# A change to a kernel

A Trainium2 kernel in Tile. Each change is traced through the code before it is run; then its result is given, and at the end why.

## The inputs

From the reference program:

~~~python
D_MODEL = 1024
BATCH = 1
SEQ = 256
DEPTH = 2
GRID_W = 64
CTX_LEN = 256
N_FOURIER_GROUPS = 4
FOURIER_GROUP = 128
FOURIER_WIDTH = N_FOURIER_GROUPS * FOURIER_GROUP
N_Q_HEADS = 8
N_KV_HEADS = 2
HEAD_DIM = 64
GROUP = N_Q_HEADS // N_KV_HEADS
ATTN_WIDTH = N_Q_HEADS * HEAD_DIM
KV_WIDTH = N_KV_HEADS * HEAD_DIM
WINDOW = 128
BLOCK = 128
ROPE_BASE = 10000.0
OFF_Q = FOURIER_WIDTH
OFF_K = OFF_Q + ATTN_WIDTH
OFF_V = OFF_K + KV_WIDTH
OFF_G = OFF_V + KV_WIDTH
IN_WIDTH = OFF_G + 2 * D_MODEL
D_FF_DENSE = 2816
N_EXPERTS = 8
TOP_K = 2
D_FF_EXPERT = 3584
N_DENSE = (DEPTH + 1) // 2
N_MOE = DEPTH // 2
N_MOD = 6
EPS = 1e-6
NEG = -1e30
kernel_name = "hybrid_fourier_swa_moe_dit"
_drawn_inputs = setup_inputs
def setup_inputs(seed: int = 0) -> dict:
    key = jax.random.key(seed)
    ks = jax.random.split(key, 21)
    f32 = jnp.float32
    nrm = lambda k, shp, s: jax.random.normal(k, shp, f32) * s
    D = D_MODEL
    return {
        "x": nrm(ks[0], (BATCH, SEQ, D), 1.0),
        "c": nrm(ks[1], (BATCH, D), 1.0),
        "ctx": nrm(ks[2], (BATCH, CTX_LEN, D), 1.0),
        "c_ctx": nrm(ks[3], (D,), 1.0),
        "w_mod": nrm(ks[4], (DEPTH, D, N_MOD * D), 0.5 * D ** -0.5),
        "b_mod": nrm(ks[5], (DEPTH, N_MOD * D), 0.02),
        "norm1_g": 1.0 + nrm(ks[6], (DEPTH, D), 0.02),
        "norm2_g": 1.0 + nrm(ks[7], (DEPTH, D), 0.02),
        "w_in": nrm(ks[8], (DEPTH, D, IN_WIDTH), D ** -0.5),
        "sink": nrm(ks[9], (DEPTH, N_Q_HEADS), 0.5),
        "w_fourier": nrm(ks[10], (DEPTH, FOURIER_WIDTH, D), FOURIER_WIDTH ** -0.5),
        "w_attn": nrm(ks[11], (DEPTH, ATTN_WIDTH, D), ATTN_WIDTH ** -0.5),
        "w_out": nrm(ks[12], (DEPTH, D, D), D ** -0.5),
        "w_gate_d": nrm(ks[13], (N_DENSE, D, D_FF_DENSE), D ** -0.5),
        "w_up_d": nrm(ks[14], (N_DENSE, D, D_FF_DENSE), D ** -0.5),
        "w_down_d": nrm(ks[15], (N_DENSE, D_FF_DENSE, D), D_FF_DENSE ** -0.5),
        "w_router": nrm(ks[16], (N_MOE, D, N_EXPERTS), D ** -0.5),
        "w_gate_e": nrm(ks[17], (N_MOE, N_EXPERTS, D, D_FF_EXPERT), D ** -0.5),
        "w_up_e": nrm(ks[18], (N_MOE, N_EXPERTS, D, D_FF_EXPERT), D ** -0.5),
        "w_down_e": nrm(ks[19], (N_MOE, N_EXPERTS, D_FF_EXPERT, D), D_FF_EXPERT ** -0.5),
        "final_g": 1.0 + nrm(ks[20], (D,), 0.02),
    }
def setup_inputs(seed=0):
    import zlib
    import numpy as np
    out = dict(_drawn_inputs(seed))
    spreads = {}
    factors = {'ctx': 2.942, 'norm1_g': 5.73, 'norm2_g': 4.626, 'sink': 8.0, 'final_g': 2.944}
    for name, (base, spread) in spreads.items():
        noise = np.random.default_rng([zlib.crc32(name.encode()), seed]).standard_normal(out[name].shape)
        drawn = base * np.exp(spread * noise) if base else spread * noise
        out[name] = __import__('jax').numpy.asarray(drawn.astype(out[name].dtype))
    for name, factor in factors.items():
        out[name] = (out[name] * factor).astype(out[name].dtype)
    return out
~~~

## The kernel

This version passes the check below. Parts that the changes do not touch are left out, as marked.

~~~python
# ... lines 1 to 5 stand in the diff
from concourse import mybir
from concourse._compat import with_exitstack
from concourse.masks import make_identity
F32 = mybir.dt.float32
F32R = mybir.dt.float32r
I32 = mybir.dt.int32
AF = mybir.ActivationFunctionType
OP = mybir.AluOpType
AX = mybir.AxisListType
PSUM = bass.MemoryType.PSUM
D = 1024
KC = D // 128
TL = 256
TC = 256
T2 = TL + TC
GRID_W = 64
# ... lines 22 to 25 left out
OFF_Q = 512
OFF_K = 1024
OFF_V = 1152
OFF_G = 1280
IN_W = 3328
FF_D = 2816
NE = 8
# ... lines 33 to 35 left out
NEG = -1e30
ROPE_BASE = 10000.0
def shape_tables():
    f = np.float32
    p = np.arange(128)
    tok = np.arange(TL)
    dd = p % HD
    inv = (f(ROPE_BASE) ** (-(np.arange(16, dtype=f)) / f(16))).astype(f)
    pos = np.where((dd // 32 == 0)[:, None], (tok // GRID_W)[None, :], (tok % GRID_W)[None, :]).astype(f)
    ang = (pos * inv[dd % 16][:, None]).astype(f).astype(np.float64)
# ... lines 46 to 48 left out
    ct = 2 * np.pi * ((np.arange(TL)[:, None] * np.arange(TL)[None, :]) % TL) / TL
    norm = 1.0 / np.sqrt(TL * 128.0)
    ctab = (np.cos(ct) * norm).reshape(2, 128, TL).transpose(1, 0, 2).reshape(128, 512)
    stab = (-np.sin(ct) * norm).reshape(2, 128, TL).transpose(1, 0, 2).reshape(128, 512)
    return np.concatenate(
        [ck, sk, np.cos(cc), np.sin(cc), ctab, stab], axis=1).astype(f)
PACE = ({"attn": 0.75, "mod": 0.3}, {"attn": 0.36, "mod": 0.65})
# ... lines 56 to 61 stand in the diff
def hybrid_kernel(ctx, tc, x, c, ctx_in, c_ctx, w_mod, b_mod, norm1_g, norm2_g, w_in, sink, w_fourier,
                  w_attn, w_out, w_gate_d, w_up_d, w_down_d, w_router, w_gate_e, w_up_e, w_down_e,
                  final_g, tabs, out, dbg=None):
    nc = tc.nc
    V, A, P_, G, S = nc.vector, nc.scalar, nc.tensor, nc.gpsimd, nc.sync
    dbg = dbg or {}
    def dump(name, ap):
        if name in dbg:
            S.dma_start(dbg[name], ap)
    const = ctx.enter_context(tc.tile_pool(name="const", bufs=1))
    rawp = ctx.enter_context(tc.tile_pool(name="raw", bufs=2))
    rA = ctx.enter_context(tc.tile_pool(name="rA", bufs=4))
    hlp = ctx.enter_context(tc.tile_pool(name="hl", bufs=3))
    ctx.enter_context(tc.manual_schedule())
    A_st = ExitStack()
# ... lines 77 to 81 left out
    def step(q):
        while bgq[q]:
            try:
                next(bgq[q][0])
                return True
            except StopIteration:
                bgq[q].pop(0)
# ... lines 89 to 100 left out
    def need(l, unit):
        while done.get((l, unit)) is None and step("mod"):
            pass
    class Stream:
        def __init__(self, units, hlp, look, raw_ahead):
            self.units, self.hlp, self.look = units, hlp, look
            self.slots = itertools.repeat((rawp, "raw"))
            self.raw, self.limb = {}, {}
# ... lines 109 to 117 left out
        def load(self):
            if self.loaded == len(self.units):
                return
            n, parts = self.units[self.loaded]
            pool, tag = next(self.slots)
            t = pool.tile([128, 8, 256], F32, name="raw", tag=tag)
            k0 = 0
            for ap, nk in parts:
                S.dma_start(t[:, k0:k0 + nk, :], ap)
                k0 += nk
            self.raw[self.loaded] = t
            self.loaded += 1
# ... lines 130 to 137 left out
                self.highs = self.hlp.tile([128, 2, 8, 128], F32R, name="wh", tag="wh", bufs=3)
# ... lines 139 to 142 left out
        def low(self):
# ... lines 144 to 148 left out
                self.lows = self.hlp.tile([128, 2, 8, 128], F32R, name="wl", tag="wl", bufs=2)
            lo = self.lows[:, k]
# ... lines 151 to 160 left out
        def take(self):
            while self.split_n <= self.next:
                self.split()
            if self.split_n == self.next + 1:
                self.low()
            r = self.limb.pop(self.next)
            self.next += 1
            return r
    def wcols(w, off_rows, n, c0, width):
        return ap_of(w, off_rows * width + c0, [[width, 128], [128 * width, n], [1, 256]])
    def mm3(stream, ps, wh, wl, ks, acts, start=True, stop=True):
        n = len(ks)
        for i, k in enumerate(ks):
            ah, al = acts[i]
# ... lines 175 to 185 left out
    ones = const.tile([128, 128], F32, name="ones")
# ... lines 187 to 207 left out
    def adaln_units(ps_pool, todo, raw_at, nraw, acc_at, nacc, queue, rows=None, may=None):
        total, first, nv0 = sum(t[2] for t in todo), todo[0], todo[0][2]
# ... lines 210 to 250 left out
        def load(i):
            l, u, nv = todo[i // 8]
            r = raw_at(i)
            queue.dma_start(r, ap_of(w_mod, l * D * NMOD * D + (i % 8) * NMOD * D + u * 512,
                                 [[KC * NMOD * D, 128], [1, 512]]))
            return r
# ... lines 257 to 291 left out
    def make_rstd(src, t0, nt):
        sl = slice(t0, t0 + nt)
# ... lines 294 to 302 left out
        ps = ps_pool.tile([128, 2], F32, name="pst", tag="t", bufs=NT_)
# ... lines 304 to 307 left out
    class Norm:
# ... lines 309 to 321 left out
        def a(self, ch, v):
            if ch >= KC:
                return
            sl = slice(v * 256, (v + 1) * 256)
# ... lines 326 to 335 left out
        def chunk(self, ch, v):
# ... lines 337 to 340 left out
            sl = slice(v * 256, (v + 1) * 256)
# ... lines 342 to 349 left out
    def two(n, nk, acts):
        w = [stream.take(), stream.take()]
        ps = [psA.tile([128, 512], F32, name="psp", tag="mm", bufs=3) for _ in range(2)]
        for k in range(nk):
            ah, al = acts(k)
# ... lines 355 to 363 left out
    def tail(nk, acts, done_with, hooks):
        w = [stream.take() for _ in range(3)]
        ps = [psA.tile([128, 512], F32, name="psp", tag="mm", bufs=3) for _ in range(3)]
        n = 0
        for v in range(2):
            sl = slice(v * 256, (v + 1) * 256)
            for i, (wh, wl) in enumerate(w):
                for k in range(nk):
                    ah, al = acts(k)
# ... lines 373 to 381 left out
    def pair(stream, psA, hh, hl, norm=None, hooks={}):
        w = [stream.take(), stream.take()]
        ps = [psA.tile([128, 512], F32, name="psp", tag="mm", bufs=3) for _ in range(2)]
        for v in range(2) if norm else (None,):
            sl = slice(v * 256, (v + 1) * 256) if norm else slice(0, T2)
# ... lines 387 to 400 left out
    def attention(l, nt, sb, ps_pool, QS, QS_at, KK, VV, o_out, prog, xp):
# ... lines 402 to 407 left out
        def scores(i):
# ... lines 409 to 417 left out
            if t < 2:
                o = (1 - t) * 128
                P_.matmul(ps[:, o:o + 128], ident_r, masks[:, t, :], start=False, stop=False,
                          skip_group_check=True)
# ... lines 422 to 443 left out
        def flip(i):
# ... lines 445 to 449 left out
            hi, lo = PT[j, t]
# ... lines 451 to 457 left out
        def values(j, t):
            k0, k1 = keys(t)
            nk = (k1 - k0) // 128
            hi, lo = PT.pop((j, t))
# ... lines 462 to 517 left out
    def fourier_second(abs_, g, ps_pool, f_out):
        for s, ab in enumerate(abs_):
# ... lines 520 to 524 left out
            sl = slice(s * 256, (s + 1) * 256)
            A.activation(f_out[:, 0, g, sl], ps, AF.Copy)
            V.tensor_tensor(f_out[:, 1, g, sl], ps, f_out[:, 0, g, sl].bitcast(F32), op=OP.subtract)
    def mixer_units(l):
        base = l * D * IN_W
# ... lines 530 to 533 left out
        us = [win(OFF_K)] + [win(c0) for c0 in ((0, OFF_Q) if l else (OFF_Q, 0))] + [win(256)]
# ... lines 535 to 545 left out
    def dense_units():
        us = []
# ... lines 548 to 568 left out
        def __init__(self, nm, pool=rA, tag="half", n=T2):
# ... lines 570 to 576 left out
    psA = psA_st.enter_context(tc.tile_pool(name="psA", bufs=2, space=PSUM))
    with ExitStack() as st:
        ld = st.enter_context(tc.tile_pool(name="ld", bufs=1))
# ... lines 580 to 597 left out
        def limbs(c, i, eng):
            h = ld.tile([128, 4, 256], F32R, name="mh", tag="mh", bufs=4)
            lo = ld.tile([128, 4, 256], F32R, name="ml", tag="ml", bufs=4)
# ... lines 601 to 681 left out
        def take():
            early_w.append(stream.take())
            early.append(psA.tile([128, 512], F32, name="psp", tag="mm", bufs=3) if len(early) < 3 else
                         psA.tile([128, 512], F32, name="psq", tag="s", bufs=2))
        def prods(tiles, chunks):
            for i in tiles:
                wh, wl = early_w[i]
# ... lines 689 to 700 left out
        def make_masks():
# ... lines 702 to 704 left out
            G.affine_select(out=mk[:, 0, :], in_=mk[:, 0, :], pattern=[[-1, 128]], base=0,
                            channel_multiplier=1, compare_op=OP.is_ge, fill=NEG)
            G.affine_select(out=mk[:, 1, :], in_=mk[:, 1, :], pattern=[[1, 128]], base=0,
                            channel_multiplier=-1, compare_op=OP.is_ge, fill=NEG)
# ... lines 709 to 776 left out
    def mixer(l, limbs, r16, psk, psv, when_mixed=None, when_merging=None, pre=(), xp=None, room=None):
# ... lines 778 to 780 left out
        def proj(nn):
            wh, wl = stream.take()
# ... lines 783 to 787 left out
        at = attn_st.enter_context(tc.tile_pool(name=f"attn{l}", bufs=1))
        KK = [[at.tile([128, T2], F32R, name=f"kk{kv}{i}") for i in range(2)] for kv in range(NKV)]
        VV = at.tile([128, 4, NKV, 128], F32R, name="VV")
        QS = {}
        def rotate(dst, ps, nn, scale):
            raw = at.tile([128, 256], F32, name="rraw", tag="rr", bufs=2)
# ... lines 794 to 827 left out
        for kv in range(NKV):
            hi, lo = KK[kv]
# ... lines 830 to 850 left out
        def first(g):
# ... lines 852 to 873 left out
        def gate(pool, tag, bufs, t=None):
# ... lines 875 to 879 left out
        def halves(src):
            for k in range(2):
                wh, wl = stream.take()
# ... lines 883 to 936 left out
    def residual(f, ps, v):
        sl = slice(v * 256, (v + 1) * 256)
        V.scalar_tensor_tensor(xT[:, f, sl], ps[:, sl], ga[:, f, v:v + 1], xT[:, f, sl], op0=OP.mult, op1=OP.add)
    def products(n, nk, acts, ssum, q, first_f, last_f, square=True, after=None):
        def done_with(f, ps):
            for v in range(n // 256):
                residual(f, ps, v)
            if square:
                sum_squares(f, ssum, q(n), 0, n)
            if after:
                after(f)
        f = first_f
        if f == 0:
            for f, ps in enumerate(two(n, nk, acts)):
                done_with(f, ps)
            f = 2
        for f in range(f, last_f):
            wh, wl = stream.take()
            ps = psA.tile([128, 512], F32, name="psp", tag="mm", bufs=3)
            mm3(stream, ps[:, :n], wh, wl, range(nk), [acts(k) for k in range(nk)])
            done_with(f, ps)
# ... lines 958 to 971 left out
    with ExitStack() as st:
        r16 = st.enter_context(tc.tile_pool(name="r16", bufs=2))
# ... lines 974 to 997 left out
        first = tail_and_pair(8, y_at, ssum, sq, A2, mod[0][:, 24:32, :], ring, dg, hh, hl)
# ... lines 999 to 1012 left out
        for a, b in PARTS:
            ah = r16.tile([128, 8, T2], F32R, name="ah", tag="ro")
            al = r16.tile([128, 8, T2], F32R, name="al", tag="ro")
            for j in range(a, b, 2):
                sg = []
                for br in range(2):
                    for k in range(2):
                        if j == 0 and br == 0:
                            ps = first[k]
                        else:
                            wh, wl = stream.take()
# ... lines 1024 to 1026 left out
                            t = ff.tile([128, 512], F32, name="sg", tag="sg", bufs=3)
# ... lines 1028 to 1039 left out
            last = b == 22
# ... lines 1041 to 1045 left out
        ring = [wide(ff, "sg", 3) for _ in range(3)] + [wide(ff, "af", 2)]
        dg = ff.tile([128, 4, 128], F32, name="dg", tag="af", bufs=2)
        psk, psv = tail_and_pair(b - a, a_at, ssum, sq, A1, mod[1][:, 0:8, :], ring, dg, hh, hl)
        dump("x2", xT)
    rawx = ctx.enter_context(tc.tile_pool(name="rawx", bufs=2, side="right"))
    stream.slots = itertools.cycle([(rawx, "rawx")] * 2 + [(rawp, "raw")] * 2)
    stream.load()
    stream.load()
    class Whole:
        def __init__(self, pool, tag, **kw):
            self.t = pool.tile([128, 2048], F32, name="raw", tag=tag, **kw)
        def load(self, ap):
            S.dma_start(self.t.rearrange("p (k n) -> p k n", k=ap.shape[1]), ap)
        def parts(self, n):
            w = 2048 // n
            return [self.t[:, i * w:i * w + w] for i in range(n)]
    class Pair:
        def __init__(self, pool, tags):
            self.t = [pool.tile([128, 1024], F32, name="raw", tag=tag) for tag in tags]
        def load(self, ap):
            k = ap.shape[1] // 2
            for i in range(2):
                S.dma_start(self.t[i].rearrange("p (k n) -> p k n", k=k), ap[:, i * k:i * k + k, :])
        def parts(self, n):
            return self.t
    class Four:
        def __init__(self, tiles):
            self.t = tiles
        def load(self, ap):
            k, m = ap.shape[1], 4 // ap.shape[1]
            for i in range(4):
                S.dma_start(self.t[i].rearrange("p a b -> p (a b)"),
                            ap[:, i // m, (i % m) * 512:(i % m) * 512 + 512])
        def parts(self, n):
            return [t.rearrange("p a b -> p (a b)") for t in self.t]
    class Rows:
        def __init__(self, t):
            self.t = t
        def load(self, ap):
            k = ap.shape[1]
            for i in range(k):
                S.dma_start(self.t[:, i * 8 // k:(i + 1) * 8 // k, :],
                            ap[:, i, :].rearrange("p (h n) -> p h n", n=256))
        def parts(self, n):
            return [self.t[:, i * 8 // n:(i + 1) * 8 // n, :] for i in range(n)]
    def single(pool, tag, **kw):
        return lambda: Whole(pool, tag, **kw)
    BL = ((0, 1024), (1024, 1024), (2048, 1024), (3072, 512))
    NB = len(BL)
    BLOCKS = [(e, b) for e in range(NE) for b in range(NB)]
    def expert_units():
# ... lines 1097 to 1102 stand in the diff
                nk = 2048 // wd
                for w in (w_gate_e, w_up_e):
                    for q in range(KC // nk):
                        us.append(ap_of(w, (e * D + q * nk * 128) * FF_E + f0,
                                        [[FF_E, 128], [128 * FF_E, nk], [1, wd]]))
            if j > 0:
                e, b = BLOCKS[j - 1]
                f0, wd = BL[b]
                for q in range(wd // 256):
# ... lines 1112 to 1118 stand in the diff
        return slot
    class Flow:
        def __init__(self, slots):
            self.us, self.free = units_of_experts, list(slots)
# ... lines 1123 to 1128 stand in the diff
                i, slot = self.n_load, self.free.pop(0)
                if i >= last_unit.get(slot, len(self.us)):
                    continue
                self.raw[i] = slot()
                self.slot[i] = slot
                self.raw[i].load(self.us[i])
                self.n_load += 1
        def add(self, slot):
            self.free.append(slot)
            self.load()
        def high(self):
            if not self.todo:
                i = self.n_high
                if i == len(self.us):
                    return
                self.hi[i] = hlp.tile([128, 2048], F32R, name="eh", tag="wh", bufs=3)
                src = self.raw[i].parts(4 if i == len(self.us) - 1 else 2 if i < 2 else 1)
# ... lines 1146 to 1155 stand in the diff
        def low(self):
            if not self.owed:
                return
# ... lines 1159 to 1171 stand in the diff
                if self.n_low < lows and self.owed:
                    self.low()
                else:
                    self.high()
        def take(self, look=2):
            i = self.next
# ... lines 1178 to 1184 stand in the diff
    before = rawx.tile([128, NE, NE], F32, name="before", bufs=1)
    G.affine_select(out=before, in_=ones[:, 0:64].rearrange("p (a b) -> p a b", a=NE),
                    pattern=[[1, NE], [-1, NE]], base=0, channel_multiplier=0, compare_op=OP.is_gt, fill=0.0)
    rt1 = lambda shape, nm: rawx.tile(shape, F32, name=nm, bufs=1)
    w_scaled = rt1([128, KC, NE], "w_scaled")
    w_sum, lgb, lg = rt1([128, NE], "w_sum"), rt1([128, NE], "lgb"), rt1([128, 2, NE], "lg")
    cmp, eq = (rt1([128, 2, NE, NE], nm) for nm in ("cmp", "eq"))
    w_shift = cmp[:, 0]
    d0, dl0 = (rawx.tile([128, 2, 128], F32R, name=nm, bufs=1) for nm in ("d0", "dl0"))
    xl = xT[:, :, 256:512].rearrange("p c (t i) -> p c t i", t=2)
# ... lines 1195 to 1203 stand in the diff
            V.tensor_scalar(d[:, t, :], slot, at[:, t, e:e + 1], on[:, t, e:e + 1],
                            op0=OP.is_equal, op1=OP.mult)
    late_weights = []
    def gather(es, base, info):
        d, dl, w = d0, dl0, 128 * len(es)
        if es[0] > 1 or base:
            d, dl = (ex.tile([128, 2, 256], F32R, name=nm, tag=tag, bufs=1) for nm, tag in
                     (("d", "ych"), ("dl", "ycl")))
        if es[0] or base:
            for i, e in enumerate(es):
                one_hot(d[:, :, i * 128:i * 128 + 128], e)
                if not base:
                    one_hot(dl[:, :, i * 128:i * 128 + 128], e, True)
        yield
        for e in es:
            if e % 3 == 2:
                x3 = raw3.tile([128, 2, KC, 128], F32R, name="x3", tag="raw3")
                info[e].update(x=[x3[:, 0], x3[:, 1]])
            else:
                info[e].update(x=[xp.tile([128, KC, 128], F32R, name=nm, tag=nm) for nm in ("xh", "xlo")])
        nk = 512 // w
        of = ([(th, d)] + ([] if base else [(tl, dl)]), [(tl, d)])
        for ch in range(0, KC, nk):
            for l in range(2):
# ... lines 1228 to 1233 left out
                for i, e in enumerate(es):
                    A.activation(info[e]["x"][l][:, ch:ch + nk, :], p[:, :, i * 128:i * 128 + 128], AF.Copy)
                yield
        if base:
            dl = d
        else:
            V.tensor_tensor(dl[:, :, :w], dl[:, :, :w].bitcast(F32), d[:, :, :w].bitcast(F32), op=OP.add)
        if late_weights:
            for _ in range(6):
                yield
            yield from late_weights.pop()()
            for _ in range(3):
                yield
        for i, e in enumerate(es):
# ... lines 1248 to 1251 left out
            for t in range(2):
                P_.matmul(p[:, 256:257], di[:, t, :], comb[:, t, e:e + 1], start=(t == 0), stop=(t == 1))
            dT = ex.tile([128, 256], F32R, name="dT", tag="dT", bufs=3)
            cs = mp.tile([128, 1], F32, name="cs", tag="cs", bufs=3)
            A.activation(dT, p[:, 0:256], AF.Copy)
            A.activation(cs, p[:, 256:257], AF.Copy)
            info[e].update(dT=dT, cs=cs)
            yield
    with ExitStack() as st:
        r16 = ctx.enter_context(tc.tile_pool(name="r8", bufs=2, side="right"))
        srow, hrow = [], []
        def rows_of_norm(lp):
            scale_cols(A2, 1, 4, g2col(1), 1)
            V.tensor_tensor(w_scaled, wr, A2[:, :, 0:1].to_broadcast([128, KC, NE]), op=OP.mult)
            V.tensor_tensor(w_shift, wr, mod[1][:, 24:32, 0:1].to_broadcast([128, KC, NE]), op=OP.mult)
            V.tensor_reduce(w_sum, w_shift.rearrange("p k e -> p e k"), AX.X, OP.add)
# ... lines 1268 to 1272 left out
            pb = psA.tile([128, NE], F32, name="pb", tag="t", bufs=NT_)
            P_.matmul(pb, ones, w_sum, start=True, stop=True)
# ... lines 1275 to 1283 left out
        def diagonals(col, q, lp, tag):
            dg = lp.tile([128, 4, 128], F32, name="dg", tag=tag, bufs=1)
            V.tensor_tensor(dg, ident[:, None, :].to_broadcast([128, 4, 128]),
                            col[:, 4 * q:4 * q + 4].to_broadcast([128, 4, 128]), op=OP.mult)
            return dg
        def row(dst, dg):
            p = psA.tile([128, 4, 128], F32, name="prow", tag="t", bufs=NT_)
            P_.matmul(p, ones, dg, start=True, stop=True)
            A.activation(dst, p, AF.Copy)
        xp = ctx.enter_context(tc.tile_pool(name="xp", bufs=2, side="right"))
# ... lines 1294 to 1296 left out
        drain("mod")
        mp = ctx.enter_context(tc.tile_pool(name="mp", bufs=1, side="right"))
        raw3 = ctx.enter_context(tc.tile_pool(name="raw3", bufs=1, side="right"))
        slots_of = [single(raw3, "raw3")] + [single(rA, "half")] * 4 + [single(r16, "ro"), single(raw2, "raw2")]
        slots_of += [single(rawp, "raw")] * 2 + [single(rawx, "rawx")] * 2
        last_unit[slots_of[0]] = unit_at[NB + 2]
# ... lines 1303 to 1315 stand in the diff
        pl = [psA.tile([128, NE], F32, name="pl", tag="s", bufs=2) for _ in range(2)]
        px = {}
        def logits(f):
            for t in range(2):
                P_.matmul(pl[t], xT[:, f, t * 128:(t + 1) * 128], w_scaled[:, f, :],
                          start=(f == 0), stop=(f == KC - 1))
# ... lines 1322 to 1326 left out
        def scaled(q, t):
            V.tensor_tensor(xa[t][q], px[t], srow[q], op=OP.mult)
            A.activation(xl[:, 4 * q:4 * q + 4, t, :], px[t], AF.Copy)
        dgs = []
        slot = cols
        G.iota(slot, pattern=[[1, 128]], base=0, channel_multiplier=0, allow_small_or_imprecise_dtypes=True)
# ... lines 1333 to 1341 left out
        ssum = mg.tile([128, TL], F32, name="ssum", tag="y1", bufs=1)
        products(TL, 8, lambda k: (yh[:, k, :], yl[:, k, :]), ssum,
                 lambda n: mg.tile([128, n], F32, name="sq", tag="sq", bufs=2), 0, 8, after=after)
        flow.add(until(unit_at[2], lambda: Pair(xp, ("xh", "xlo"))))
        flow.high()
# ... lines 1347 to 1354 left out
        for t in range(2):
            V.scalar_tensor_tensor(lg[:, t, :], pl[t], rstd[:, t:t + 1], lgb, op0=OP.mult, op1=OP.add)
        me = lg[:, :, :, None].to_broadcast([128, 2, NE, NE])
        ot = lg[:, :, None, :].to_broadcast([128, 2, NE, NE])
        V.tensor_tensor(cmp, ot, me, op=OP.is_gt)
        V.tensor_tensor(eq, ot, me, op=OP.is_equal)
        V.tensor_tensor(eq, eq, before[:, None].to_broadcast([128, 2, NE, NE]), op=OP.mult)
        V.tensor_tensor(cmp, cmp, eq, op=OP.add)
        V.tensor_reduce(rank, cmp, AX.X, OP.add)
        V.tensor_scalar(sel, rank, 1.5, None, op0=OP.is_lt)
        pp = psA.tile([128, 3, NE], F32, name="pp", tag="t", bufs=NT_)
        P_.matmul(pp[:, 0, :], upto, sel[:, 0, :], start=True, stop=True)
        P_.matmul(pp[:, 1, :], ones, sel[:, 0, :], start=True, stop=False)
        P_.matmul(pp[:, 1, :], upto, sel[:, 1, :], start=False, stop=True)
        P_.matmul(pp[:, 2, :], ones, sel[:, 0, :], start=True, stop=False)
        P_.matmul(pp[:, 2, :], ones, sel[:, 1, :], start=False, stop=True)
        scaled(1, 1)
        flow.add(until(unit_at[NB], lambda: Rows(xT[:, :, 0:256])))
        def normed(q):
            for t in range(2):
                x_ = xa[t][q].rearrange("p k i -> p (k i)")
                V.scalar_tensor_tensor(x_, x_, rstd[:, t:t + 1], hrow[q].rearrange("p k i -> p (k i)"),
                                       op0=OP.mult, op1=OP.add)
                A.activation(th[:, t, q * 512:(q + 1) * 512], x_, AF.Copy)
        def low_limbs(q):
            for t in range(2):
# ... lines 1381 to 1400 stand in the diff
        flow.low()
        flow.high()
        next(g0)
# ... lines 1404 to 1409 stand in the diff
        dump("x3", xT)
    A_st.close()
    with ExitStack() as st:
        ex = st.enter_context(tc.tile_pool(name="ex", bufs=2))
        ga2b = xT[:, :, 0:128]
        fgb = xT[:, :, 128:256]
        slots_of += [single(r16, "ro")]
        flow.free += slots_of[-1:]
        flow.free.append(until(unit_at[NB], lambda: Four(
            [ex.tile([128, 4, 128], F32, name="raw", tag=tag, bufs=n)
             for tag, n in (("yt", 2), ("yt", 2), ("ych", 1), ("ycl", 1))])))
        flow.load()
        def weights():
            mx = mp.tile([128, 2], F32, name="mx")
            V.tensor_reduce(mx, lg, AX.X, OP.max)
            V.tensor_tensor(lg, lg, mx[:, :, None].to_broadcast([128, 2, NE]), op=OP.subtract)
            yield
            A.activation(comb, lg, AF.Exp)
            yield
            V.tensor_tensor(comb, comb, sel, op=OP.mult)
            V.tensor_reduce(mx, comb, AX.X, OP.add)
            V.reciprocal(mx, mx)
            V.tensor_tensor(comb, comb, mx[:, :, None].to_broadcast([128, 2, NE]), op=OP.mult)
        def rows_of_gates():
            dg = []
            for q in range(2):
                dg.append(ex.tile([128, 4, 128], F32, name="dgx", tag="yt"))
                V.tensor_tensor(dg[q], ident[:, None, :].to_broadcast([128, 4, 128]),
                                ga[:, 4 * q:4 * q + 4, 0:1].to_broadcast([128, 4, 128]), op=OP.mult)
            yield
            for q in range(2):
                p = psB.tile([128, 4, 128], F32, name="pgb", tag="t")
                P_.matmul(p, ones, dg[q], start=True, stop=True)
                A.activation(ga2b[:, 4 * q:4 * q + 4, :], p, AF.Copy)
                yield
        def row_of_final_gain():
            rows = []
            for q in range(2):
                r = ex.tile([128, 4, 128], F32, name="fgr", tag="yt")
# ... lines 1449 to 1452 left out
            for q in range(2):
                p = psB.tile([128, 4, 128], F32, name="pfg", tag="t", bufs=2)
                P_.matmul(p.rearrange("p k i -> p (k i)"), ones[0:1, :], rows[q], start=True, stop=True)
                A.activation(fgb[:, 4 * q:4 * q + 4, :], p, AF.Copy)
                yield
        def scatter(py, info):
            yt = []
            for q in range(2):
                yt.append(ex.tile([128, 4, 128], F32, name="yt", tag="yt"))
# ... lines 1462 to 1464 left out
            for q in range(2):
                yh = ex.tile([128, 4, 128], F32R, name="ych", tag="ych", bufs=1)
                yl = ex.tile([128, 4, 128], F32R, name="ycl", tag="ycl", bufs=1)
                A.activation(yh, yt[q], AF.Copy)
                yield
                V.tensor_tensor(yl, yt[q], yh.bitcast(F32), op=OP.subtract)
                yield
                for t in range(2):
                    p = psB.tile([128, 4, 128], F32, name="psc", tag="t", bufs=2)
                    P_.matmul(p, info["dT"][:, t * 128:(t + 1) * 128], yh, start=True, stop=False)
                    P_.matmul(p, info["dT"][:, t * 128:(t + 1) * 128], yl, start=False, stop=True)
                    V.tensor_tensor(xl[:, 4 * q:4 * q + 4, t, :], xl[:, 4 * q:4 * q + 4, t, :], p, op=OP.add)
                    yield
        last = {}
        def scale_last(q, py, info):
            yt = last[q] = ex.tile([128, 4, 128], F32, name="ytl", tag="yt")
            V.scalar_tensor_tensor(yt, py[q].rearrange("p (k i) -> p k i", k=4), info["cs"],
                                   ga2b[:, 4 * q:4 * q + 4, :], op0=OP.mult, op1=OP.mult)
        def finish(info):
            xg = {}
            def to_tokens(t, q):
                xs = xl[:, 4 * q:4 * q + 4, t, :]
                p = psB.tile([128, 4, 128], F32, name="psc", tag="t", bufs=2)
                P_.matmul(p, info["dT"][:, t * 128:(t + 1) * 128].bitcast(F32), last[q], start=True, stop=True)
                V.tensor_tensor(xs, xs, p, op=OP.add)
                sq = ex.tile([128, 4, 128], F32, name="sq", tag="sg", bufs=1)
                A.activation(sq, xs, AF.Square, accum_out=ssq[:, q, t:t + 1])
            def norm(t):
                V.tensor_tensor(ss4[:, t:t + 1], ssq[:, 0, t:t + 1], ssq[:, 1, t:t + 1], op=OP.add)
                make_rstd(ss4[:, t:t + 1], t, 1)
            def gain(t):
                xg[t] = ex.tile([128, 4, 128], F32, name="xg", tag=("eah", "sg")[t], bufs=1)
                V.tensor_tensor(xg[t], xl[:, 0:4, t, :], fgb[:, 0:4, :], op=OP.mult)
            def write(t):
                fo = ex.tile([128, 4, 128], F32, name="fo", tag=("eal", "yt")[t], bufs=1 + t)
                V.scalar_tensor_tensor(fo, xl[:, 4:8, t, :], rstd[:, t:t + 1], fgb[:, 4:8, :],
                                       op0=OP.mult, op1=OP.mult)
                A.activation(xg[t], xg[t], AF.Copy, scale=rstd[:, t:t + 1])
# ... lines 1503 to 1510 left out
            gain(0)
            gain(1)
            norm(1)
            write(0)
            write(1)
        def experts(base, flow):
# ... lines 1517 to 1524 stand in the diff
                for _ in range(3):
                    next(g)
            act, aT, py = {}, {}, {}
            end = len(BLOCKS)
            due, point = [], [0]
            def at(n, f):
                due.append((point[0] + n, f))
            def pass_point():
                point[0] += 1
                for x in [x for x in due if x[0] <= point[0]]:
# ... lines 1535 to 1543 stand in the diff
                        P_.matmul(ps, x[:, k, :], w[:, c:c + 512], start=(start and ps_id[i] not in seen),
# ... lines 1545 to 1557 stand in the diff
                eb = []
                def copy():
# ... lines 1560 to 1568 stand in the diff
            for j in range(end + 1):
                if j < end:
                    e, b = BLOCKS[j]
                    wd = BL[b][1]
                    nk = 2048 // wd
                    if j == NB and base == 0:
                        bgq["attn"].append(rows_of_gates())
                    if j == 2:
                        bgq["attn"].append(gather([1], base, info))
                    if j == 17 and base == 0:
# ... lines 1579 to 1589 stand in the diff
                    sg = []
                    for br, ps in enumerate((pg, pu)):
                        nu = KC // nk
                        for q in range(nu):
                            unit(e, [(ps[:, h:h + 512], q * nk + k, k * wd + h)
                                     for k in range(nk) for h in range(0, wd, 512)],
                                 xh, xlo, q == 0, q == nu - 1, 0 if j == 0 and br == 0 and q == 0 else 2)
                            if j == 0 and br == 0:
                                if q < 2:
                                    next(g)
                                elif q == 2:
                                    bgq["attn"].insert(0, g)
                        if br == 0 and j > 0:
                            transpose_act(act.pop(j - 1), aT, j - 1, base)
# ... lines 1604 to 1615 stand in the diff
                        at(3 if near else 5, times if br else silu)
                if j > 0:
                    e, b = BLOCKS[j - 1]
                    wd = BL[b][1]
                    ah, al = aT.pop(j - 1)
                    if b == 0:
                        py = [psB.tile([128, 512], F32, name=f"py{q}", tag=f"y{q}", bufs=1) for q in range(2)]
                    if j == end:
                        drain("attn")
                    for q in range(wd // 256):
                        tg = [(py[z], 2 * q + fc, fc * 1024 + z * 512) for fc in range(2) for z in range(2)]
                        stop = b == NB - 1 and q == wd // 256 - 1
                        if j == end and stop:
                            w = flow.take()
                            for z in range(2):
                                for x, wx in ((ah, w[0]), (al, w[0]), (ah, w[1])):
                                    for fc in range(2):
                                        P_.matmul(py[z], x[:, 2 * q + fc, :],
                                                  wx[:, fc * 1024 + z * 512:fc * 1024 + z * 512 + 512],
                                                  start=False, stop=(wx is w[1] and fc == 1))
                                scale_last(z, py, info[e])
                            finish(info[e])
                        else:
                            unit(e, tg, ah, al, b == 0 and q == 0, stop)
                        if j == end - 1 and q == 2:
                            transpose_act(act.pop(j), aT, j, base)
                    if j < end and b == NB - 1:
                        drain("attn")
                        bgq["attn"].append(scatter(py, info[e]))
            drain("attn")
        def transpose_act(a, aT, j, base):
            e, b = BLOCKS[j]
            n = BL[b][1] // 128
            tags = ("eah", "eal") if j < len(BLOCKS) - 1 else ("ych", "ycl")
            ah, al = (ex.tile([128, n, 128], F32R, name=tag, tag=tag, bufs=1) for tag in tags)
            for k0 in range(0, n, 4):
                p = psB.tile([128, 4, 128], F32, name="pat", tag="t", bufs=2)
                for k in range(4):
# ... lines 1654 to 1663 stand in the diff
        if not dbg.get("no_over"):
            n_most = nc.values_load(most[0:1, 0:1], min_val=0, max_val=TL)
            with tc.If(n_most > 128):
                experts(128, Flow(slots_of))
_INS = ['x', 'c', 'ctx', 'c_ctx', 'w_mod', 'b_mod', 'norm1_g', 'norm2_g', 'w_in', 'sink', 'w_fourier',
        'w_attn', 'w_out', 'w_gate_d', 'w_up_d', 'w_down_d', 'w_router', 'w_gate_e', 'w_up_e', 'w_down_e',
        'final_g']
def kernel(**inputs):
    import concourse.bacc as bacc
    from concourse.bass_utils import run_bass_kernel_spmd
# ... lines 1674 to 1679 left out
    args.append(nc.dram_tensor("out_0", (1, TL, D), F32, kind="ExternalOutput").ap())
# ... lines 1681 to 1684 left out
~~~

## The check

Each version is built for the chip and then run in the instruction-level simulator with its race detector on. The run must end, and the outputs must be finite and agree with the reference within bounds. A version can fail by a data race, a semaphore race, a deadlock, NaN or inf, wrong values, a read of memory that it has not written, or a refusal by the build. The simulator fills memory that was never written with NaN and refuses most reads of bytes that still belong to an earlier tile. Tile gives a tile its slot at its first write; tiles of one tag take their slots in the order in which the code first writes them, while other ready work may be reordered; a deadlock over slots is found when the kernel is built.

## Change 1, to the kernel above

~~~diff
--- before.py
+++ after.py
@@ -1,5 +1,5 @@
 import itertools
-from contextlib import ExitStack
+from contextlib import ExitStack, nullcontext
 import numpy as np
 import concourse.bass as bass
 import concourse.tile as tile
@@ -56,6 +56,7 @@
 LAG = (9, 20)
 NT_ = 3
 NTAB = 2 * 256 + 256 + 1024
+FEW = 64
 def ap_of(t, off, pat):
     return bass.AP(tensor=t.tensor, offset=t.offset + off, ap=pat)
 @with_exitstack
@@ -1097,6 +1098,8 @@
         us = []
         for j in range(len(BLOCKS) + 1):
             unit_at.append(len(us))
+            if j < len(BLOCKS) and j > 1 and BL[BLOCKS[j][1]][1] == 1024:
+                whole[len(us) + 2] = BLOCKS[j][0]
             if j < len(BLOCKS):
                 e, b = BLOCKS[j]
                 f0, wd = BL[b]
@@ -1112,7 +1115,7 @@
                     us.append(ap_of(w_down_e, (e * FF_E + f0 + q * 256) * D,
                                     [[D, 128], [128 * D, 2], [1, D]]))
         return us
-    unit_at = []
+    unit_at, whole = [], {}
     last_unit = {}
     def until(unit, slot):
         last_unit[slot] = unit
@@ -1123,6 +1126,7 @@
             self.raw, self.slot, self.hi, self.lo = {}, {}, {}, {}
             self.n_load = self.n_high = self.n_low = self.next = 0
             self.todo, self.owed = [], []
+            self.tokens = None
             self.load()
         def load(self):
             while self.free and self.n_load < len(self.us):
@@ -1146,10 +1150,15 @@
                 wd = 2048 // len(src)
                 self.todo = [(i, x, slice(wd * k, wd * k + wd), k == len(src) - 1) for k, x in enumerate(src)]
             i, x, sl, last = self.todo.pop(0)
-            A.activation(self.like(self.hi[i][:, sl], x), x, AF.Copy)
+            with self.if_split(i):
+                A.activation(self.like(self.hi[i][:, sl], x), x, AF.Copy)
             self.owed.append((i, x, sl, last))
             if last:
                 self.n_high += 1
+        def if_split(self, i):
+            return tc.If(self.tokens[whole[i]] > FEW) if self.goes_whole(i) else nullcontext()
+        def goes_whole(self, i):
+            return self.tokens is not None and i in whole and len(self.raw[i].parts(1)) == 1
         @staticmethod
         def like(t, x):
             return t.rearrange("p (k n) -> p k n", k=x.shape[1]) if len(x.shape) == 3 else t
@@ -1159,13 +1168,17 @@
             i, x, sl, last = self.owed.pop(0)
             if i not in self.lo:
                 self.lo[i] = hlp.tile([128, 2048], F32R, name="el", tag="wl", bufs=2)
-            V.tensor_tensor(self.like(self.lo[i][:, sl], x), x, self.like(self.hi[i][:, sl], x).bitcast(F32),
-                            op=OP.subtract)
+            with self.if_split(i):
+                V.tensor_tensor(self.like(self.lo[i][:, sl], x), x, self.like(self.hi[i][:, sl], x).bitcast(F32),
+                                op=OP.subtract)
             if last:
                 self.n_low += 1
-                del self.raw[i]
-                self.free.append(self.slot.pop(i))
-                self.load()
+                if not self.goes_whole(i):
+                    self.release(i)
+        def release(self, i):
+            del self.raw[i]
+            self.free.append(self.slot.pop(i))
+            self.load()
         def upto(self, highs, lows):
             highs, lows = min(highs, len(self.us)), min(lows, len(self.us))
             while self.n_low < lows or self.n_high < highs:
@@ -1178,7 +1191,7 @@
             self.upto(i + 1, i + 1)
             self.upto(i + 1 + look, i + min(look, 1) + 1)
             self.next += 1
-            return self.hi.pop(i), self.lo.pop(i)
+            return self.hi.pop(i), self.lo.pop(i), i in self.raw and self.raw[i].parts(1)[0]
     units_of_experts = expert_units()
     wr = const.tile([128, KC, NE], F32, name="wr")
     S.dma_start(wr, ap_of(w_router, 0, [[NE, 128], [128 * NE, KC], [1, NE]]))
@@ -1195,9 +1208,9 @@
     upto = rawx.tile([128, 128], F32, name="upto", bufs=1)
     G.affine_select(out=upto, in_=ones, pattern=[[1, 128]], base=0, channel_multiplier=-1,
                     compare_op=OP.is_gt, fill=0.0)
-    upper = const.tile([128, 1], F32, name="upper")
-    G.memset(upper, 0.0)
-    G.memset(upper[64:128, :], -1.0)
+    back = const.tile([128, 128], F32R, name="back")
+    G.affine_select(out=back, in_=ones, pattern=[[1, 128]], base=64, channel_multiplier=-1,
+                    compare_op=OP.is_equal, fill=0.0)
     def one_hot(d, e, low=False):
         at, on = (posl, sel_few) if low else (pos, sel)
         for t in range(2):
@@ -1303,13 +1316,15 @@
         flow = Flow(slots_of)
         th = mp.tile([128, 2, D], F32R, name="th")
         tl = mp.tile([128, 2, D], F32R, name="tl")
-        pos, sel, comb, rank, sel_few = (mp.tile([128, 2, NE], F32, name=nm) for nm in
-                                         ("pos", "sel", "comb", "rank", "sel_few"))
+        sel, comb, rank, sel_few = (mp.tile([128, 2, NE], F32, name=nm) for nm in
+                                    ("sel", "comb", "rank", "sel_few"))
         posl = rank
         most = mp.tile([128, 1], I32, name="most")
         counts = mp.tile([128, NE], I32, name="counts")
         cnt = mp.tile([128, 1], F32, name="cnt")
-        few, keep = (mp.tile([128, NE], F32, name=nm) for nm in ("few", "keep"))
+        at_of = mp.tile([128, 3, NE], F32, name="at_of")
+        pos = at_of[:, 0:2, :]
+        few = mp.tile([128, NE], F32, name="few")
         gate_cols(1, 2, 0.5, 1)
         xa = [[lp.tile([128, 4, 128], F32, name="xa", tag="U" if q else "ab", bufs=2) for q in range(2)]
               for t in range(2)]
@@ -1381,20 +1396,22 @@
                 sl = slice(q * 512, (q + 1) * 512)
                 V.tensor_tensor(tl[:, t, sl], xa[t][q].rearrange("p k i -> p (k i)"), th[:, t, sl].bitcast(F32),
                                 op=OP.subtract)
+        V.tensor_copy(at_of, pp)
+        V.tensor_copy(counts, at_of[:, 2, :])
+        one_hot(d0, 0)
         normed(0)
-        V.tensor_copy(pos, pp[:, 0:2, :])
-        one_hot(d0, 0)
-        V.tensor_scalar(few, pp[:, 2, :], 64.5, None, op0=OP.is_lt)
+        V.tensor_scalar(few, at_of[:, 2, :], FEW + 0.5, None, op0=OP.is_lt)
         V.tensor_scalar(posl, pos, 64.0, None, op0=OP.add)
         V.tensor_tensor(sel_few, sel, few[:, None, :].to_broadcast([128, 2, NE]), op=OP.mult)
         one_hot(dl0, 0, True)
-        V.tensor_copy(counts, pp[:, 2, :])
         low_limbs(0)
-        V.tensor_scalar(keep, few, upper, 1.0, op0=OP.mult, op1=OP.add)
-        V.tensor_reduce(cnt, pp[:, 2, :], AX.X, OP.max)
         psA_st.close()
         psB = ctx.enter_context(tc.tile_pool(name="psB", bufs=2, space=PSUM))
         info0 = [{} for _ in range(NE)]
+        tokens = [nc.values_load(counts[0:1, e:e + 1], min_val=0, max_val=TL,
+                                 engines=[mybir.EngineType.PE, mybir.EngineType.DVE, mybir.EngineType.Activation])
+                  for e in range(NE)]
+        flow.tokens = tokens
         g0 = gather([0], 0, info0)
         next(g0)
         next(g0)
@@ -1404,6 +1421,7 @@
         flow.low()
         normed(1)
         low_limbs(1)
+        V.tensor_reduce(cnt, at_of[:, 2, :], AX.X, OP.max)
         V.tensor_copy(most, cnt)
         gate_cols(1, 5, 1.0, 1)
         mixer_st[1].close()
@@ -1517,8 +1535,6 @@
             info = info0 if base == 0 else [{} for _ in range(NE)]
             if base == 0:
                 g = g0
-                tokens = [nc.values_load(counts[0:1, e:e + 1], min_val=0, max_val=TL,
-                                         engines=[mybir.EngineType.PE]) for e in range(NE)]
             else:
                 V.tensor_scalar(pos, pos, -128.0, None, op0=OP.add)
                 g = gather([0], base, info)
@@ -1535,9 +1551,9 @@
                     due.remove(x)
                     x[1]()
             def unit(e, targets, hi, lo, first, last, look=2):
-                wh, wl = flow.take(look)
+                at_ = flow.next
+                wh, wl, raw = flow.take(look)
                 pass_point()
-                x1, x2 = hi, lo
                 def products(x, w, start, stop):
                     seen = set()
                     for i, (ps, k, c) in enumerate(targets):
@@ -1545,13 +1561,24 @@
                                   stop=(stop and ps_id[i] not in ps_id[i + 1:]))
                         seen.add(ps_id[i])
                 ps_id = [t[0].offset + id(t[0].tensor) for t in targets]
-                products(x1, wh, first, False)
+                def split_products(n):
+                    products(hi, wh, first, False)
+                    if n == 3:
+                        products(lo, wh, False, False)
+                    products(hi, wl, False, last)
                 if base:
-                    products(x2, wh, False, False)
+                    split_products(3)
+                elif raw is not False:
+                    with tc.If(tokens[e] > FEW) as many:
+                        split_products(3)
+                    with many.Else():
+                        products(hi.bitcast(F32), raw, first, last)
+                    flow.release(at_)
                 else:
-                    with tc.If(tokens[e] > 64):
-                        products(x2, wh, False, False)
-                products(x1, wl, False, last)
+                    products(hi, wh, first, False)
+                    with tc.If(tokens[e] > FEW):
+                        products(lo, wh, False, False)
+                    products(hi, wl, False, last)
                 pass_point()
                 tick()
             def fold(ps, wd, e, when):
@@ -1560,9 +1587,10 @@
                     eb.append(ex.tile([128, 1024], F32R, name="eb", tag="eb", bufs=1))
                     A.activation(eb[0][:, :wd], ps[:, :wd], AF.Copy)
                 def add():
-                    for c in range(0, wd, 512):
-                        P_.matmul(ps[:, c:c + 512], info[e]["back"], eb[0][:, c:c + 512], start=False, stop=True,
-                                  skip_group_check=True)
+                    with tc.If(tokens[e] <= FEW):
+                        for c in range(0, wd, 512):
+                            P_.matmul(ps[:, c:c + 512], back, eb[0][:, c:c + 512], start=False, stop=True,
+                                      skip_group_check=True)
                 if not base:
                     at(when[0], copy)
                     at(when[1], add)
@@ -1579,11 +1607,6 @@
                         bgq["attn"].append(row_of_final_gain())
                     if b == (2 if e == 1 else 1) and e % 2 and e + 2 < NE:
                         bgq["attn"].append(gather([e + 1, e + 2], base, info))
-                    if b == 0 and not base:
-                        info[e]["back"] = ex.tile([128, 128], F32R, name="back", tag="back", bufs=2)
-                        G.affine_select(out=info[e]["back"], in_=few[:, e:e + 1].to_broadcast([128, 128]),
-                                        pattern=[[1, 128]], base=64, channel_multiplier=-1,
-                                        compare_op=OP.is_equal, fill=0.0)
                     xh, xlo = info[e]["x"]
                     pg = psB.tile([128, 1024], F32, name="pgt", tag="g", bufs=1)
                     pu = psB.tile([128, 1024], F32, name="pup", tag="u", bufs=1)
@@ -1604,12 +1627,9 @@
                         def silu(ps=ps, wd=wd):
                             sg.append(ex.tile([128, 1024], F32, name="sg", tag="sg", bufs=1))
                             A.activation(sg[0][:, :wd], ps[:, :wd], AF.Silu)
-                        def times(ps=ps, wd=wd, e=e, j=j, sg=sg):
+                        def times(ps=ps, wd=wd, j=j, sg=sg):
                             s = sg[0][:, :wd]
-                            if base:
-                                V.tensor_tensor(s, s, ps[:, :wd], op=OP.mult)
-                            else:
-                                V.scalar_tensor_tensor(s, s, keep[:, e:e + 1], ps[:, :wd], op0=OP.mult, op1=OP.mult)
+                            V.tensor_tensor(s, s, ps[:, :wd], op=OP.mult)
                             act[j] = s
                         near = j == end - 1 and br == 1
                         fold(ps, wd, e, (1, 2) if near else (1, 4))
@@ -1654,10 +1674,13 @@
                     P_.transpose(p[:, k, :], a[:, (k0 + k) * 128:(k0 + k + 1) * 128], ident)
                 h, lo = ah[:, k0:k0 + 4, :], al[:, k0:k0 + 4, :]
                 A.activation(h, p, AF.Copy)
-                V.tensor_tensor(lo, p, h.bitcast(F32), op=OP.subtract)
-                if not base:
-                    V.scalar_tensor_tensor(h[:, :, 64:128], lo[:, :, 0:64].bitcast(F32), few[:, e:e + 1],
-                                           h[:, :, 64:128].bitcast(F32), op0=OP.mult, op1=OP.add)
+                if base:
+                    V.tensor_tensor(lo, p, h.bitcast(F32), op=OP.subtract)
+                else:
+                    with tc.If(tokens[e] > FEW) as many:
+                        V.tensor_tensor(lo, p, h.bitcast(F32), op=OP.subtract)
+                    with many.Else():
+                        V.tensor_tensor(h[:, :, 64:128], p[:, :, 0:64], h[:, :, 0:64].bitcast(F32), op=OP.subtract)
             aT[j] = (ah, al)
         late_weights.append(weights)
         experts(0, flow)
~~~

### Trace

1. Hunks in order.
- `FEW = 64`, `nullcontext` import.
- `expert_units`: `whole[len(us)+2] = e` for blocks j>1 of width 1024.
- `Flow`: `tokens`, `if_split`, `goes_whole`, `release`; the hi and lo writes (tags wh, wl) of whole units go under `tc.If`; `take` also returns raw.
- `upper` removed; `back` becomes a const F32R [128,128] built from `ones`.
- `at_of` [128,3,8] replaces `pos`; `keep` removed.
- `pp` (PSUM tag t) copied once to `at_of`; `counts`, `few`, `cnt` read SBUF; `tokens` loaded earlier, on PE, DVE and ACT.
- `unit`: If/Else, the Else doing fp32 products from raw, then `flow.release`.
- `fold.add` under `If(tokens <= FEW)`; per-expert `back` removed.
- `times` without `keep`; `transpose_act` If/Else.

2. Which unit is whole? For wd=1024, nk=2, so each of gate and up has 8/2=4 units. Index +2 is gate q=2, chunks 4 and 5. The raw layout is `(k n)` with k=2, n=1024; targets use column `k*wd+h` = 0, 512, 1024, 1536, all inside [128,2048]. For q=2 `first` and `last` are both False, so no branch carries a start or a stop. Whole blocks are j=2, 4, 5, 6, 8 and so on. A final block has wd=512 and is never whole, so `w[0], w[1]` at j==end are unaffected by the third tuple element.

3. Is `goes_whole(i)` consistent between high, low and take? `tokens` is set before the expert loop. unit_at runs 0, 8, 20 (block 1: 8 gate/up plus 4 down units), so the first whole unit is 22. The highs issued before `flow.tokens = tokens` reach only the first few units. In `low`, `goes_whole` is read before `del self.raw[i]`. In `take`, `upto(i+1,i+1)` has released every non-whole unit, so `i in self.raw` is True only for whole ones. Slot kinds: Pair is limited to units below 20, Four and Rows to units below unit_at[4]=20+12+12=44 (block 3: nk=4, 2+2 units plus 4 down is 8, so the figure is 20+12+8=40). Unit 22 may sit in Four (`parts` gives 4 tiles, not whole) or Rows (`parts(1)` gives one 3-D view [128,8,256]).

4. Does unit 22 land in Rows? If so, `len(parts(1))==1`, raw is 3-D, and `w[:, c:c + 512]` with c=512 would index a dim of size 8: a build error. The free list is FIFO. Initial `slots_of` has 1+4+2+2+2=11 slots, taking units 0 to 10. Pair is added and takes 11, Rows takes 12. Early `flow.low()` calls free slots: unit 0 has 2 parts. The printed order is high, (hidden lines), low, high, low. With two lows before the `ex` block, unit 0's slot (raw3) is freed and takes 13. Then "ro" and Four take 14 and 15. With fewer lows before, these three permute among 13 to 15.
From then on units release in order and each freed slot takes the next index. Units 1 to 10 free and give 16 to 25. Unit 11 (Pair) is dropped since 26≥20. Unit 12 (Rows) gives 26. So 22 = 15+7 takes unit 7's slot, `rawp`, a Whole. If unit 0's slot is freed later, Four gets 14, unit 0 gives 15 and unit 7 still gives 22. Rows holds 12, 26, and next roughly 26+15 ≥ 40, so at most a unit below 40; the next whole unit is 42. Rows never meets a whole unit.

5. Slot deadlock from the later release? A whole unit's slot is freed after its products rather than at its low, about one unit later. About 13 slots circulate with a look-ahead of 2, so `self.raw[i]` exists when `high` needs it. The reload's new tile of the tag waits on matmuls already traced before it. No cycle forms there.

6. Conditional writes: `hi[i]` and `lo[i]` are written under `If(tokens>64)` and read under the same condition in a later If. With 512 assignments over 8 experts, the mean is 64, so both branches run. When the branch is skipped, hi and lo are neither written nor read. A wh slot first written in an If waits for the tile three earlier: at `take(i)` high(i+2) reuses i-1's slot, whose products are traced earlier. The wl slot: low(i+1) with bufs=2 reuses i-1's, also traced earlier. An If is scheduled as one unit, and all its dependencies precede it in trace order.

7. Numerics of the Else. In few mode `dl` = d plus the one-hot at pos+64, so `hi` holds th at columns 0–63 and tl at 64–127. `hi.bitcast(F32)` times raw fp32 gives th·w and tl·w rows, the same layout as the split units; both operands are F32, accumulating with start=False on bits set by q=0. `back`: value i+64−p==0, so out[i] += eb[i+64] for i<64. Earlier it was scaled by `few`; now it is gated by `<=64`, matching `few` (count<64.5). `eb` copies all 128 partitions, written either way.

8. Removing `keep`: rows 64–127 of `s` now hold silu(low gate)·(low up), small and finite. After the transpose they are columns 64–127 of p and h. The Else writes `h[:,:,64:128] = p[0:64] − h[0:64]`, overwriting them with the low limb; output and input column ranges are disjoint, with one PSUM input. `al` is unwritten in few mode. Who reads it? `products(lo, wh)` under `If(>FEW)` for down units (never whole). But the j==end tail reads unconditionally: `for x, wx in ((ah, w[0]), (al, w[0]), (ah, w[1]))`. That is block 31, expert 7, last q=1, chunks 2 and 3 of `al` (tag ycl). Before the change `lo` was always written. Now, if expert 7 has ≤64 tokens, this matmul reads `al` bytes never written under that tile, still those of an earlier ycl tile. The old code would also have counted low·wh twice in few mode, once in rows 64–127 through h and once through `al`. That is an error at low-limb scale, which could pass within bounds. The read is therefore a real fault whenever count[7] ≤ 64.

9. Moved reads. `at_of` is written first, then `counts`, `one_hot` and `cnt` read it; `pp` is last read before `psA_st.close()`. `counts` is written before `values_load`. The base=128 flow has `tokens=None`, so nothing is whole there and `lo` is always written.

10. Weighing. The fault in step 8 depends on data: expert 7's count against a mean of exactly 64, roughly even odds, slightly favouring ≤64 since routing skew from the shared shift leaves more experts below the mean. A build refusal of tiles first written inside an If is not shown by the printed lines. If count[7]>64 the version should pass. The forecast is a read of stale `al` bytes in the final matmuls.

Verdict before the run: it reads memory that it has not written, or goes out of bounds (chance of passing: 40 in 100).

### Result

The version read memory that it had not written, or went out of bounds.

~~~text
RuntimeError: Attempt to read data for sbuf tensor ycl_16578 (id: 2151) accessed memory that's potentially conflicting with
  - ycl_16025 (line 1485, id: 2071)
~~~

## Trying a fix

Step 8 found this fault. `ycl_16578` is the low-limb tile `al` of `transpose_act`, and `ycl_16025`, line 1485, is the `yl` of `scatter` beneath it. The repair must put the tail's `(al, w[0])` products under the condition that writes `al`.

~~~diff
--- before.py
+++ after.py
@@ -1650,8 +1650,9 @@
                             for z in range(2):
                                 for x, wx in ((ah, w[0]), (al, w[0]), (ah, w[1])):
-                                    for fc in range(2):
-                                        P_.matmul(py[z], x[:, 2 * q + fc, :],
-                                                  wx[:, fc * 1024 + z * 512:fc * 1024 + z * 512 + 512],
-                                                  start=False, stop=(wx is w[1] and fc == 1))
+                                    with nullcontext() if base or x is not al else tc.If(tokens[e] > FEW):
+                                        for fc in range(2):
+                                            P_.matmul(py[z], x[:, 2 * q + fc, :],
+                                                      wx[:, fc * 1024 + z * 512:fc * 1024 + z * 512 + 512],
+                                                      start=False, stop=(wx is w[1] and fc == 1))
                                 scale_last(z, py, info[e])
                             finish(info[e])
~~~

With at most 64 tokens for expert 7, `al` is neither written nor read; with more, both happen. The last matmul, which carries `stop`, stays outside the If, and the overflow pass keeps all its products. Two more Ifs on PE resemble those in `unit`, so a build refusal is unlikely. The main risk is a second fault in the last expert's path, or a value error that the stopped run hid. Chance of passing: 86 in 100.

The patched version passed the check.

The run confirms that the read is gone and the values hold within the bounds in the simulator; the patched version was not run on a chip. The patch cures the fault: `al` is now read only under the condition that writes it. It gives up no part of the change. The cost is two more Ifs on PE in the tail of `experts(0, flow)`; the other readers of `al`, inside `unit`, already stand under that condition.

## Why change 1 failed

The rule comes from the check: most reads of bytes that still belong to an earlier tile are refused, and this matmul's read was. Before the change, the unconditional `V.tensor_tensor(lo, p, h.bitcast(F32), op=OP.subtract)` gave `al` its slot and its values ahead of the tail's matmuls, whatever the token count.

By the code, a chip would add stale `ycl` data times `w[0]` into expert 7's output. That term is likely of low-limb size, and whether it breaks the bounds was not run.

The trace in hindsight. The forecast before the first run was right, by the real cause; step 8 decided it. The result implies that expert 7 got at most 64 tokens, and the pass of the patched version shows that the build accepts tiles first written inside an If.

Step 3 first gave `unit_at[4]` as 44 and corrected it itself to 40, which is right: `unit_at` runs 0, 8, 20, 32, 40.

The slot order in step 4 rested on left-out lines. Its "units release in order" fails from unit 22 on: `take` of 22 already runs the low of 23 and releases it, before `flow.release` of 22; the slot of 22 itself is not affected. Step 7 has the layout of `hi` right but its reason wrong: by `of`, `hi` is formed from `(th, d)` and `(tl, dl)` while `dl` is still the one-hot at `pos` + 64 alone, and `d` is added to `dl` only afterwards. Step 10's odds were a guess.

To carry over. When a tile's write moves under a runtime `If`, list every reader of that tile, special-cased last-iteration code that bypasses the common helper included, and check that each runs only when a write of the bytes it reads has run.
